# A change to a kernel

A Trainium2 kernel in Tile. Each change is traced through the code before it is run; then its result is given, and at the end why.

## The inputs

From the reference program:

~~~python
D_MODEL = 1024
BATCH = 1
SEQ = 512
DEPTH = 2
CHUNK = 64
N_MIXERS = 2
HEAD_SIZE = 64
N_HEADS = D_MODEL // HEAD_SIZE
D_FF = 4 * D_MODEL
CONV_WIDTH = 3
D_DECAY_LORA = 64
D_AAA_LORA = 64
D_MV_LORA = 32
D_GATE_LORA = 160
N_CONV_LAYERS = (DEPTH + 1) // 2
N_RWKV_LAYERS = DEPTH // 2
N_VRES = max(N_RWKV_LAYERS - 1, 0)
N_MOD = 6
NORM_EPS = 1e-6
GN_EPS = 64e-5
kernel_name = "hybrid_shortconv_rwkv7_adaln_encoder"
_drawn_inputs = setup_inputs
def setup_inputs(seed: int = 0) -> dict:
    key = jax.random.key(seed)
    ks = iter(jax.random.split(key, 40))
    D = D_MODEL
    nrm = lambda shape, s: jax.random.normal(next(ks), shape, jnp.float32) * s
    uni = lambda shape, lo, hi: jax.random.uniform(next(ks), shape, jnp.float32, lo, hi)
    NC, NR, NV = N_CONV_LAYERS, N_RWKV_LAYERS, N_VRES
    return {
        "x": nrm((BATCH, SEQ, D), 1.0),
        "c": nrm((BATCH, D), 1.0),
        "norm_g": 1.0 + nrm((DEPTH, 2, D), 0.05),
        "final_g": 1.0 + nrm((D,), 0.05),
        "ada_w": nrm((DEPTH, D, N_MOD * D), 0.5 * D ** -0.5),
        "ada_b": nrm((DEPTH, N_MOD * D), 0.02),
        "conv_w_in": nrm((NC, D, 3 * D), D ** -0.5),
        "conv_w": nrm((NC, CONV_WIDTH, D), CONV_WIDTH ** -0.5),
        "conv_w_out": nrm((NC, D, D), D ** -0.5),
        "rw_mu": uni((NR, 6, D), 0.0, 1.0),
        "rw_w_rkv": nrm((NR, 3, D, D), D ** -0.5),
        "rw_w_o": nrm((NR, D, D), D ** -0.5),
        "rw_w0": uni((NR, D), -6.5, -1.5),
        "rw_w1": nrm((NR, D, D_DECAY_LORA), D ** -0.5),
        "rw_w2": nrm((NR, D_DECAY_LORA, D), 0.1 * D_DECAY_LORA ** -0.5),
        "rw_a0": nrm((NR, D), 0.1),
        "rw_a1": nrm((NR, D, D_AAA_LORA), D ** -0.5),
        "rw_a2": nrm((NR, D_AAA_LORA, D), 0.1 * D_AAA_LORA ** -0.5),
        "rw_g1": nrm((NR, D, D_GATE_LORA), D ** -0.5),
        "rw_g2": nrm((NR, D_GATE_LORA, D), D_GATE_LORA ** -0.5),
        "rw_k_k": 0.85 + nrm((NR, D), 0.05),
        "rw_k_a": 1.0 + nrm((NR, D), 0.05),
        "rw_r_k": nrm((NR, N_HEADS, HEAD_SIZE), 0.1),
        "rw_ln_w": 1.0 + nrm((NR, D), 0.05),
        "rw_ln_b": nrm((NR, D), 0.02),
        "rw_v0": 1.0 + nrm((NV, D), 0.1),
        "rw_v1": nrm((NV, D, D_MV_LORA), D ** -0.5),
        "rw_v2": nrm((NV, D_MV_LORA, D), 0.1 * D_MV_LORA ** -0.5),
        "mlp_w1": nrm((DEPTH, D, D_FF), D ** -0.5),
        "mlp_w2": nrm((DEPTH, D_FF, D), D_FF ** -0.5),
    }
def setup_inputs(seed=0):
    import zlib
    import numpy as np
    out = dict(_drawn_inputs(seed))
    spreads = {}
    factors = {'rw_w1': 8.0,
     'rw_w2': 8.0,
     'rw_a0': 8.0,
     'rw_a1': 8.0,
     'rw_a2': 8.0,
     'rw_k_k': 3.521,
     'rw_k_a': 3.091,
     'rw_ln_w': 8.0,
     'rw_ln_b': 29.266}
    for name, (base, spread) in spreads.items():
        noise = np.random.default_rng([zlib.crc32(name.encode()), seed]).standard_normal(out[name].shape)
        drawn = base * np.exp(spread * noise) if base else spread * noise
        out[name] = __import__('jax').numpy.asarray(drawn.astype(out[name].dtype))
    for name, factor in factors.items():
        out[name] = (out[name] * factor).astype(out[name].dtype)
    return out
~~~

## The kernel

This version passes the check below.

~~~python
import math
from contextlib import ExitStack
import concourse.bass as bass
import concourse.tile as tile
from concourse import mybir
from concourse.masks import make_identity
from concourse._compat import with_exitstack
F32 = mybir.dt.float32
F32R = mybir.dt.float32r
AF = mybir.ActivationFunctionType
ALU = mybir.AluOpType
PSUM = bass.MemoryType.PSUM
DRAM = bass.MemoryType.DRAM
P = 128
D = 1024
T = 512
KB = D // P
NFF = 4
C0 = math.exp(-0.5)
NBIG, NTMP, NRAW, NCV = 36, 8, 2, 3
NORM_EPS = 1e-6
GN_EPS = 64e-5
VEC = {n: i for i, n in enumerate(
    ["c", "ng00", "ng01", "ng10", "ng11", "fg"]
    + [f"ab{l}{v}" for l in range(2) for v in range(6)]
    + ["cw0", "cw1", "cw2"] + [f"mu{i}" for i in range(6)]
    + ["w0", "a0", "kk", "ka", "rk", "lnw", "lnb"])}
NVEC = len(VEC)
@with_exitstack
def trunk(ctx: ExitStack, tc: tile.TileContext, x_in, vec_in, ada0, ada, cin_a, wmain,
          l1_in, g1_in, l2_in, g2_in, out, stop=None):
    nc = tc.nc
    V, A, G, PE = nc.vector, nc.scalar, nc.gpsimd, nc.tensor
    const = ctx.enter_context(tc.tile_pool(name="const", bufs=1))
    ps = ctx.enter_context(tc.tile_pool(name="ps", bufs=8, space=PSUM))
    dram = ctx.enter_context(tc.tile_pool(name="dram", bufs=1, space=DRAM))
    pool = ctx.enter_context(tc.tile_pool(name="pool", bufs=1))
    cnt = [0]
    def uid():
        cnt[0] += 1
        return cnt[0]
    def bank(shape=(P, T)):
        return ps.tile(list(shape), F32, tag="ps", name=f"ps{uid()}")
    def sm(shape, bufs=2):
        return const.tile(list(shape), F32, tag="s" + "_".join(map(str, shape)), name=f"sm{uid()}", bufs=bufs)
    def big(shape=(P, 2, T), dt=F32R):
        return pool.tile(list(shape), dt, tag="b", name=f"b{uid()}", bufs=NBIG)
    def wtile(shape):
        return pool.tile(list(shape), F32R, tag="w", name=f"w{uid()}", bufs=2 * NCV)
    def tmp(dt=F32):
        return pool.tile([P, T], dt, tag="t", name=f"t{uid()}", bufs=NTMP)
    def pair():
        t = big()
        return t[:, 0], t[:, 1]
    def blocks():
        t = [big(dt=F32) for _ in range(KB // 2)]
        return [t[k // 2][:, k % 2] for k in range(KB)]
    x = blocks()
    vec = const.tile([P, NVEC * KB], F32, name="vec")
    for k in range(KB):
        nc.sync.dma_start(x[k], x_in[:, k * T:(k + 1) * T])
    nc.sync.dma_start(vec, vec_in)
    def vv(n, k=None):
        o = VEC[n] * KB
        return vec[:, o:o + KB] if k is None else vec[:, o + k:o + k + 1]
    ident = const.tile([P, P], F32, name="ident")
    make_identity(nc, ident)
    ones = const.tile([P, P], F32, name="ones")
    G.memset(ones, 1.0)
    epsn = const.tile([P, 1], F32, name="epsn")
    G.memset(epsn, NORM_EPS)
    epsg = const.tile([P, 1], F32, name="epsg")
    G.memset(epsg, GN_EPS)
    cact = const.tile([P, KB], F32, name="cact")
    A.activation(cact, vv("c"), AF.Sigmoid)
    V.tensor_tensor(cact, cact, vv("c"), op=ALU.mult)
    wst = dict(raw={}, cv={}, nraw=0, ncv=0, pos=0)
    NW = wmain.shape[0]
    def split(dst_hi, dst_lo, src, eng=None):
        A.copy(dst_hi, src)
        (eng or V).tensor_tensor(dst_lo, src, dst_hi.bitcast(F32), op=ALU.subtract)
    def raw(src, shape=(P, KB, P)):
        t = pool.tile(list(shape), F32, tag="raw", name=f"raw{uid()}", bufs=NRAW)
        nc.sync.dma_start(t, src)
        return t
    def w_raw(upto):
        while wst["nraw"] < min(upto, NW):
            i = wst["nraw"]
            wst["raw"][i] = raw(wmain[i].rearrange("p (k m) -> p k m", m=P))
            wst["nraw"] += 1
    def w_conv(upto):
        while wst["ncv"] < min(upto, NW):
            i = wst["ncv"]
            w_raw(i + 1)
            hi, lo = wtile((P, KB, P)), wtile((P, KB, P))
            split(hi, lo, wst["raw"].pop(i))
            wst["cv"][i] = (hi, lo)
            wst["ncv"] += 1
    def w_take(n):
        i = wst["pos"]
        wst["pos"] += n
        w_conv(i + n)
        return [wst["cv"].pop(i + q) for q in range(n)]
    def w_ahead():
        w_conv(wst["pos"] + NCV - 1)
        w_raw(wst["pos"] + NCV - 1 + NRAW - 1)
    FULL = slice(0, T)
    HALVES = [slice(0, T // 2), slice(T // 2, T)]
    def passes(dst, whi, wlo, ahi, alo, start, stop):
        PE.matmul(dst, whi, ahi, start=start, stop=False)
        PE.matmul(dst, whi, alo, start=False, stop=False)
        PE.matmul(dst, wlo, ahi, start=False, stop=stop)
    def linear(n, acts, halves=(FULL,)):
        ws = w_take(n)
        pt = [bank() for _ in range(n)]
        for sl in halves:
            for k in range(KB):
                hi, lo = acts[k]
                for i in range(n):
                    passes(pt[i][:, sl], ws[i][0][:, k, :], ws[i][1][:, k, :], hi[:, sl], lo[:, sl],
                           k == 0, k == KB - 1)
        w_ahead()
        return pt
    mods = {(l, v): const.tile([P, KB], F32, name=f"mod{l}{v}") for l in range(2) for v in range(6)}
    ada_units = [(l, v, hc, g) for l in range(2) for v in ((2, 3, 4, 5) if l == 0 else range(6))
                 for hc in range(2) for g in range(4)]
    ast = dict(raw={}, n=0, d=0, acc={})
    def ada_pump(n):
        for _ in range(n):
            if ast["n"] >= len(ada_units):
                return
            while ast["d"] < min(len(ada_units), ast["n"] + 2):
                ast["raw"][ast["d"]] = raw(ada[ast["d"]].rearrange("p (k m) -> p k m", m=T), (P, 2, T))
                ast["d"] += 1
            l, v, hc, g = ada_units[ast["n"]]
            t = ast["raw"].pop(ast["n"])
            if g == 0:
                ast["acc"][hc] = tmp()
            acc = ast["acc"][hc]
            for kk in range(2):
                k = 2 * g + kk
                if k == 0:
                    V.tensor_scalar(acc, t[:, kk], cact[:, k:k + 1], None, op0=ALU.mult)
                else:
                    V.scalar_tensor_tensor(acc, t[:, kk], cact[:, k:k + 1], acc, op0=ALU.mult, op1=ALU.add)
            if hc == 1 and g == 3:
                pt = bank((P, KB))
                for i in range(KB):
                    PE.matmul(pt[:, i:i + 1], ast["acc"][i // 4][:, (i % 4) * P:(i % 4 + 1) * P], ones[:, 0:1],
                              start=True, stop=True)
                V.tensor_tensor(mods[l, v], pt, vv(f"ab{l}{v}"), op=ALU.add)
            ast["n"] += 1
    def ada_until(l, v):
        want = max(i for i, u in enumerate(ada_units) if u[:2] == (l, v)) + 1
        ada_pump(max(0, want - ast["n"]))
    def add_sq(acc, k, sl):
        if k == 0:
            A.activation(acc[:, sl], x[k][:, sl], AF.Square)
        else:
            w = sl.stop - sl.start
            t = tmp()
            A.activation(t[:, :w], x[k][:, sl], AF.Square)
            V.tensor_tensor(acc[:, sl], acc[:, sl], t[:, :w], op=ALU.add)
    def new_acc():
        return tmp()
    def rstd_bcast(acc, sl):
        n = (sl.stop - sl.start) // P
        pt = bank((P, n))
        for i in range(n):
            o = sl.start + i * P
            PE.matmul(pt[:, i:i + 1], acc[:, o:o + P], ones[:, 0:1], start=True, stop=True)
        sd = sm((P, 4))
        A.activation(sd[:, :n], pt, AF.Sqrt, scale=1.0 / D, bias=epsn)
        V.reciprocal(sd[:, :n], sd[:, :n])
        dg = tmp().rearrange("p (n m) -> p n m", m=P)
        V.tensor_tensor(dg[:, :n, :], ident.unsqueeze(1).broadcast_to([P, n, P]),
                        sd[:, :n].unsqueeze(2).broadcast_to([P, n, P]), op=ALU.mult)
        pb = bank((P, n * P))
        PE.matmul(pb, ones, dg[:, :n, :], start=True, stop=True)
        return pb
    def h_block(k, sl, pb, g, sh, hi, lo=None):
        w = sl.stop - sl.start
        t = tmp()
        V.scalar_tensor_tensor(t[:, :w], x[k][:, sl], g[:, k:k + 1], pb, op0=ALU.mult, op1=ALU.mult)
        A.activation(hi[:, sl], t[:, :w], AF.Identity, bias=sh[:, k:k + 1])
        if lo is not None:
            V.scalar_tensor_tensor(lo[:, sl], t[:, :w], sh[:, k:k + 1], hi[:, sl].bitcast(F32),
                                   op0=ALU.add, op1=ALU.subtract)
    class Norm:
        def __init__(self, l, s, acc, split_h=True):
            self.l, self.s, self.acc, self.split_h, self.h = l, s, acc, split_h, None
        def half(self, sl):
            l, s = self.l, self.s
            if self.h is None:
                self.g = const.tile([P, KB], F32, name=f"gs{l}{s}")
                V.scalar_tensor_tensor(self.g, mods[l, 3 * s + 1], 1.0, vv(f"ng{l}{s}"), op0=ALU.add, op1=ALU.mult)
                self.h = [pair() for _ in range(KB)] if self.split_h else blocks()
            pb = rstd_bcast(self.acc, sl)
            for k in range(KB):
                hl = self.h[k] if self.split_h else (self.h[k],)
                h_block(k, sl, pb, self.g, mods[l, 3 * s], *hl)
    class FinalNorm:
        def __init__(self, acc):
            self.acc = acc
        def half(self, sl):
            pb = rstd_bcast(self.acc, sl)
            w = sl.stop - sl.start
            for k in range(KB):
                t = tmp()
                V.scalar_tensor_tensor(t[:, :w], x[k][:, sl], vv("fg", k), pb, op0=ALU.mult, op1=ALU.mult)
                nc.sync.dma_start(out[:, k * T + sl.start:k * T + sl.stop], t[:, :w])
    def dump():
        for k in range(KB):
            nc.sync.dma_start(out[:, k * T:(k + 1) * T], x[k])
    def residual(pt, m, sl, gt):
        V.scalar_tensor_tensor(x[m][:, sl], pt[:, sl], gt[:, m:m + 1], x[m][:, sl], op0=ALU.mult, op1=ALU.add)
    def out_linear(acts, gt, nxt, side=lambda: None):
        for m in range(KB - 2):
            pt = linear(1, acts)[0]
            residual(pt, m, FULL, gt)
            add_sq(nxt.acc, m, FULL)
            side()
        ws = w_take(2)
        pt = [bank(), bank()]
        for sl in HALVES:
            for i in range(2):
                for k in range(KB):
                    passes(pt[i][:, sl], ws[i][0][:, k, :], ws[i][1][:, k, :], acts[k][0][:, sl], acts[k][1][:, sl],
                           k == 0, k == KB - 1)
            for i in range(2):
                residual(pt[i], KB - 2 + i, sl, gt)
                add_sq(nxt.acc, KB - 2 + i, sl)
            if sl.start == 0:
                w_ahead()
            nxt.half(sl)
    def mlp(l, norm, mknext, side=lambda: None):
        gt = mods[l, 5]
        for q in range(NFF):
            hid = []
            while len(hid) < KB:
                first = q == 0 and not hid
                for pt in linear(3 if first else 1, norm.h, HALVES if first else (FULL,)):
                    r = tmp()
                    A.activation(r, pt, AF.Relu)
                    V.tensor_tensor(r, r, r, op=ALU.mult)
                    hid.append(pair())
                    split(*hid[-1], r)
                    side()
            if q < NFF - 1:
                for m in range(KB):
                    residual(linear(1, hid)[0], m, FULL, gt)
                    side()
            else:
                nxt = mknext(new_acc())
                out_linear(hid, gt, nxt, side)
        return nxt
    acc = new_acc()
    for k in range(KB):
        add_sq(acc, k, FULL)
    pb = rstd_bcast(acc, FULL)
    g0 = const.tile([P, KB], F32, name="gs00")
    h = []
    npre = 6
    pts = [bank() for _ in range(npre)]
    for k in range(KB):
        arw = [big((P, KB // 2, 2 * P), F32) for _ in range(2)]
        for i in range(2):
            nc.sync.dma_start(arw[i], ada0[k].rearrange("p (i k m) -> p i k m", i=2, m=2 * P)[:, i])
        wr = big((P, npre * P), F32)
        nc.sync.dma_start(wr, cin_a[k])
        aa = tmp()[:, :2 * P]
        for kk in range(KB):
            src = arw[kk // 4][:, kk % 4]
            if kk == 0:
                V.tensor_scalar(aa, src, cact[:, kk:kk + 1], None, op0=ALU.mult)
            else:
                V.scalar_tensor_tensor(aa, src, cact[:, kk:kk + 1], aa, op0=ALU.mult, op1=ALU.add)
        pm = bank((P, 2))
        for i in range(2):
            PE.matmul(pm[:, i:i + 1], aa[:, i * P:(i + 1) * P], ones[:, 0:1], start=True, stop=True)
        V.tensor_tensor(mods[0, 0][:, k:k + 1], pm[:, 0:1], vv("ab00", k), op=ALU.add)
        V.tensor_tensor(mods[0, 1][:, k:k + 1], pm[:, 1:2], vv("ab01", k), op=ALU.add)
        V.scalar_tensor_tensor(g0[:, k:k + 1], mods[0, 1][:, k:k + 1], 1.0, vv("ng00", k), op0=ALU.add, op1=ALU.mult)
        h.append(pair())
        h_block(k, FULL, pb, g0, mods[0, 0], *h[k])
        whi, wlo = big((P, npre * P)), big((P, npre * P))
        split(whi, wlo, wr, G)
        for i in range(npre):
            passes(pts[i], whi[:, i * P:(i + 1) * P], wlo[:, i * P:(i + 1) * P], *h[k], k == 0, k == KB - 1)
    w_ahead()
    ada_pump(1)
    ob = []
    for j in range(KB):
        pc, pv, pg = pts[3 * j:3 * j + 3] if j < 2 else [linear(1, h)[0] for _ in range(3)]
        cs = tmp()
        A.copy(cs, pc)
        u = tmp()
        V.tensor_tensor(u, cs, pv, op=ALU.mult)
        t = tmp()
        A.activation(t, u, AF.Identity, scale=vv("cw2", j))
        V.scalar_tensor_tensor(t[:, 1:], u[:, :T - 1], vv("cw1", j), t[:, 1:], op0=ALU.mult, op1=ALU.add)
        V.scalar_tensor_tensor(t[:, 2:], u[:, :T - 2], vv("cw0", j), t[:, 2:], op0=ALU.mult, op1=ALU.add)
        V.tensor_tensor(t, t, pg, op=ALU.mult)
        ob.append(pair())
        split(*ob[j], t)
        ada_pump(4)
    ada_until(0, 4)
    n01 = Norm(0, 1, new_acc())
    out_linear(ob, mods[0, 2], n01)
    if stop == "conv":
        return dump()
    n10 = mlp(0, n01, lambda acc: Norm(1, 0, acc, split_h=False), side=lambda: ada_pump(1))
    ada_until(1, 5)
    if stop == "mlp0":
        return dump()
    NCH = T // 64
    h = n10.h
    xs = dram.tile([P, KB, T], F32, name="xs")
    for k in range(KB):
        nc.sync.dma_start(xs[:, k], x[k])
    blk = const.tile([P, P], F32, name="blk")
    G.memset(blk, 0.0)
    G.memset(blk[0:64, 0:64], 1.0)
    G.memset(blk[64:, 64:], 1.0)
    cen = const.tile([P, P], F32, name="cen")
    V.scalar_tensor_tensor(cen, blk, -1.0 / 64, ident, op0=ALU.mult, op1=ALU.add)
    mk = const.tile([P, 2, P], F32, name="mk")
    G.memset(mk, 1.0)
    for i, op in ((0, ALU.is_gt), (1, ALU.is_ge)):
        G.affine_select(out=mk[:, i], in_=mk[:, i], pattern=[[1, P]], compare_op=op, fill=0.0, base=0,
                        channel_multiplier=-1)
    mask = const.tile([P, 2, 64], F32, name="mask")
    V.tensor_copy(mask[0:64], mk[0:64, :, 0:64])
    V.tensor_copy(mask[64:], mk[64:, :, 64:])
    cmask = const.tile([P, T], F32, name="cmask")
    G.memset(cmask, 1.0)
    G.memset(cmask.rearrange("p (c t) -> p c t", t=64)[:, :, 0:1], 0.0)
    omu = const.tile([P, KB], F32, name="omu")
    V.tensor_scalar(omu, vv("mu3"), -1.0, 1.0, op0=ALU.mult, op1=ALU.add)
    oka = const.tile([P, KB], F32, name="oka")
    V.tensor_scalar(oka, vv("ka"), -1.0, 1.0, op0=ALU.mult, op1=ALU.add)
    dh = blocks()
    def diff(k, sl):
        o = 1 if sl.start == 0 else 0
        V.tensor_tensor(dh[k][:, sl.start + o:sl.stop], h[k][:, sl.start + o - 1:sl.stop - 1],
                        h[k][:, sl.start + o:sl.stop], op=ALU.subtract)
        if o:
            A.activation(dh[k][:, 0:1], h[k][:, 0:1], AF.Identity, scale=-1.0)
    def mix(n, k, sl, hi, lo, first=False):
        w = sl.stop - sl.start
        t = tmp()
        if first:
            diff(k, sl)
        if n == 3:
            A.activation(t[:, :w], h[k][:, sl], AF.Identity, scale=omu[:, k:k + 1])
            V.scalar_tensor_tensor(t[:, 1:w], h[k][:, :w - 1], vv("mu3", k), t[:, 1:w], op0=ALU.mult, op1=ALU.add)
        else:
            V.scalar_tensor_tensor(t[:, :w], dh[k][:, sl], vv(f"mu{n}", k), h[k][:, sl], op0=ALU.mult, op1=ALU.add)
        split(hi[:, sl], lo[:, sl], t[:, :w])
    def mixed(n, halves=(FULL,), first=False):
        r = [pair() for _ in range(KB)]
        for sl in halves:
            for k in range(KB):
                mix(n, k, sl, *r[k], first)
        return r
    xk = mixed(2, HALVES, True)
    kb, ar = [], []
    kkps = bank((P, 4, KB, 2))
    while len(kb) < KB:
        for pt in (linear(1, xk) if kb else linear(3, xk, HALVES)):
            j = len(kb)
            kb.append(big(dt=F32))
            ar.append(big(dt=F32))
            A.copy(kb[j][:, 0], pt)
            A.activation(ar[j][:, 0], pt, AF.Identity, scale=vv("kk", j))
            sq = tmp()
            A.activation(sq, pt, AF.Square, scale=vv("kk", j))
            for b in range(4):
                PE.matmul(kkps[:, b, j, :], sq[:, b * P:(b + 1) * P], blk[:, 0:P:64], start=True, stop=True)
    rn = const.tile([P, 4, KB, 2], F32, name="rn")
    A.activation(rn, kkps, AF.Sqrt)
    V.tensor_scalar(rn, rn, 1e-12, None, op0=ALU.max)
    V.reciprocal(rn, rn)
    def narrow(src, ncol, rep):
        hi, lo = big((P, KB, P)), big((P, KB, P))
        for r in range(rep):
            split(hi[:, :, r * ncol:(r + 1) * ncol], lo[:, :, r * ncol:(r + 1) * ncol], src)
        return hi, lo
    l1r = raw(l1_in.rearrange("p (k m) -> p k m", m=P))
    lora = {}
    for n, o in ((1, 0), (4, 64)):
        wt = narrow(l1r[:, :, o:o + 64], 64, 2)
        pt = bank()
        for k in range(KB):
            t = pair()
            mix(n, k, FULL, *t)
            passes(pt, wt[0][:, k], wt[1][:, k], *t, k == 0, k == KB - 1)
        lora[n] = pt
    g1v = g1_in.rearrange("p (k m) -> p k m", m=160)
    ga = narrow(raw(g1v[:, :, 0:128]), 128, 1)
    gbr = raw(g1v[:, :, 128:160], (P, KB, 32))
    gb = narrow(gbr, 32, 4)
    pga, pgb = bank(), bank()
    for k in range(KB):
        t = pair()
        mix(5, k, FULL, *t)
        passes(pga, ga[0][:, k], ga[1][:, k], *t, k == 0, k == KB - 1)
        passes(pgb, gb[0][:, k], gb[1][:, k], *t, k == 0, k == KB - 1)
    def rows(t, r0, src):
        nc.sync.dma_start(t[r0:r0 + src.shape[0]], src)
    w2r, a2r = (pool.tile([P, D], F32, tag="raw", name=f"l2r{i}", bufs=NRAW) for i in range(2))
    for r in range(2):
        rows(w2r, 64 * r, l2_in[0:64])
        rows(a2r, 64 * r, l2_in[64:128])
    w2h, a2h, l2l = big((P, D)), big((P, D)), big((P, D))
    A.copy(w2h, w2r)
    A.copy(a2h, a2r)
    V.tensor_tensor(l2l[0:64], w2r[0:64], w2h[0:64].bitcast(F32), op=ALU.subtract)
    V.tensor_tensor(l2l[64:], a2r[64:], a2h[64:].bitcast(F32), op=ALU.subtract)
    wahl = big()
    wa, aa = wahl[:, 0], wahl[:, 1]
    wt = tmp()
    A.activation(wt, lora[1], AF.Tanh)
    A.copy(wa, wt)
    V.tensor_tensor(wa[64:], wt[64:], wa[64:].bitcast(F32), op=ALU.subtract)
    A.copy(aa, lora[4])
    V.tensor_tensor(aa[0:64], lora[4][0:64], aa[0:64].bitcast(F32), op=ALU.subtract)
    gahl = pair()
    gt_ = tmp()
    A.activation(gt_, pga, AF.Sigmoid)
    split(*gahl, gt_)
    gb3 = tmp(F32R)
    gt_ = tmp()
    A.activation(gt_[0:96], pgb[0:96], AF.Sigmoid)
    A.copy(gb3[0:96], gt_[0:96])
    V.tensor_tensor(gb3[32:64], gt_[32:64], gb3[32:64].bitcast(F32), op=ALU.subtract)
    g2r = raw(g2_in[0:P], (P, D))
    g2h, g2l = big((P, D)), big((P, D))
    split(g2h, g2l, g2r)
    g3r = pool.tile([P, D], F32, tag="raw", name="g3r", bufs=NRAW)
    for r in range(3):
        rows(g3r, 32 * r, g2_in[P:160])
    g3 = big((P, D))
    A.copy(g3[0:96], g3r[0:96])
    V.tensor_tensor(g3[64:96], g3r[64:96], g3[64:96].bitcast(F32), op=ALU.subtract)
    gs = dram.tile([P, KB, T], F32, name="gs")
    for j in range(KB):
        ms = slice(j * P, (j + 1) * P)
        pw, pa = bank(), bank()
        PE.matmul(pw, w2h[:, ms], wa, start=True, stop=False)
        PE.matmul(pw, l2l[0:64, ms], wa[0:64], start=False, stop=True)
        PE.matmul(pa, a2h[:, ms], aa, start=True, stop=False)
        PE.matmul(pa, l2l[64:, ms], aa[64:], start=False, stop=True)
        A.activation(ar[j][:, 1], pw, AF.Sigmoid, bias=vv("w0", j))
        A.activation(kb[j][:, 1], pa, AF.Sigmoid, bias=vv("a0", j))
    for j in range(KB):
        ms = slice(j * P, (j + 1) * P)
        pg = bank()
        passes(pg, g2h[:, ms], g2l[:, ms], *gahl, True, False)
        PE.matmul(pg, g3[0:96, ms], gb3[0:96], start=False, stop=True)
        gt_ = tmp()
        A.copy(gt_, pg)
        nc.sync.dma_start(gs[:, j], gt_)
    eend = []
    TT = [big((P, 16, 64), F32) for _ in range(4)]
    sc1 = dram.tile([P, 64, 64], F32, name="sc1")
    sc2 = dram.tile([2, P, 32, 32], F32, name="sc2")
    for j in range(KB):
        al, e, kt, bt = ar[j][:, 0], ar[j][:, 1], kb[j][:, 0], kb[j][:, 1]
        V.tensor_tensor_scan(e, cmask, e, 0.0, op0=ALU.mult, op1=ALU.add)
        ei = tmp()
        A.activation(ei, e, AF.Exp, scale=C0)
        A.activation(e, e, AF.Exp, scale=-C0)
        eend.append(const.tile([P, NCH], F32, name=f"eend{j}"))
        e3 = e.rearrange("p (c t) -> p c t", t=64)
        A.copy(eend[j], e3[:, :, 63])
        rb = tmp()
        A.copy(rb.rearrange("p (b h m) -> p b h m", b=4, h=2), rn[:, :, j, :].unsqueeze(3).broadcast_to([P, 4, 2, 64]))
        pb = bank()
        for b in range(4):
            PE.matmul(pb[:, b * P:(b + 1) * P], rb[:, b * P:(b + 1) * P], ident, start=True, stop=True)
        V.tensor_tensor(al, al, pb, op=ALU.mult)
        m = tmp()
        A.activation(m, bt, AF.Identity, scale=vv("ka", j), bias=oka[:, j:j + 1])
        V.tensor_tensor(bt, bt, ei, op=ALU.mult)
        V.scalar_tensor_tensor(bt, al, -1.0, bt, op0=ALU.mult, op1=ALU.mult)
        al3 = al.rearrange("p (c t) -> p c t", t=64)
        V.tensor_tensor(al3[:, :, 1:], al3[:, :, 1:], e3[:, :, :63], op=ALU.mult)
        V.tensor_tensor(m, m, ei, op=ALU.mult)
        V.tensor_tensor(kt, kt, m, op=ALU.mult)
        pab = bank((P, NCH, 64))
        for c in range(NCH):
            for hh in range(2):
                hr, cs = slice(64 * hh, 64 * hh + 64), slice(64 * c, 64 * c + 64)
                PE.matmul(pab[hr, c], bt[hr, cs], al[hr, cs], start=True, stop=True)
        o = 8 * (j % 2)
        V.tensor_tensor(TT[j // 2][:, o:o + 8], pab, mask[:, 0].unsqueeze(1).broadcast_to([P, NCH, 64]), op=ALU.mult)
        nc.sync.dma_start(sc1.rearrange("(j g r) s t -> (r s) j g t", j=KB, r=2)[:, j], TT[j // 2][:, o:o + 8])
    xr = mixed(0)
    for j in range(KB):
        V.tensor_tensor(ar[j][:, 1], ar[j][:, 1], linear(1, xr)[0], op=ALU.mult)
    Xs = []
    for q in range(2):
        X = big((P, 32, 32), F32)
        nc.sync.dma_start(X, sc1[:, 32 * q:32 * q + 32, 32 * q:32 * q + 32])
        Xs.append(X)
    tms = [tmp() for _ in range(3)]
    for t in range(30, 0, -1):
        for eng, q, c0, c1, tm in ((V, 0, 0, 32, tms[0]), (V, 1, 0, 24, tms[1]), (G, 1, 24, 32, tms[2])):
            X, c0 = Xs[q], max(c0, t + 1)
            if c0 < c1:
                w = c1 - c0
                tv = tm[:, :t * w].rearrange("p (s c) -> p s c", c=w)
                eng.tensor_tensor(tv, X[:, :t, t:t + 1].broadcast_to([P, t, w]),
                                  X[:, t:t + 1, c0:c1].broadcast_to([P, t, w]), op=ALU.mult)
                eng.tensor_tensor(X[:, :t, c0:c1], X[:, :t, c0:c1], tv, op=ALU.add)
    for q in range(2):
        X = Xs[q]
        G.memset(X.rearrange("p s t -> p (s t)")[:, 0:1024:33], 1.0)
        nc.sync.dma_start(sc2[q], X)
        for par in range(2):
            o = 64 * par + 32 * q
            for g in range(4):
                nc.sync.dma_start(TT[g][o:o + 32, :, 32 * q:32 * q + 32],
                                  sc2[q].rearrange("(g u r) s c -> s r g u c", r=2, g=4)[:, par, g])
    xv = mixed(3)
    vt = blocks()
    for j in range(KB):
        v_last = A.copy(vt[j], linear(1, xv)[0])
    for g in range(4):
        T1 = tmp().rearrange("p (u t) -> p u t", t=32)
        V.transpose(T1, TT[g][:, :, 0:32])
        pw = bank((P, 16, 32))
        for u in range(16):
            for o in (0, 64):
                PE.matmul(pw[o + 32:o + 64, u], TT[g][o:o + 32, u, 32:], T1[o:o + 32, u], start=True, stop=True)
        W1 = tmp().rearrange("p (u t) -> p u t", t=32)
        for o in (0, 64):
            A.copy(W1[o + 32:o + 64], pw[o + 32:o + 64])
        pt = bank((P, 16, 32))
        for u in range(16):
            for o in (0, 64):
                PE.matmul(pt[o:o + 32, u], W1[o + 32:o + 64, u], TT[g][o + 32:o + 64, u, 32:], start=True, stop=True)
        for o in (0, 64):
            A.copy(TT[g][o:o + 32, :, 32:], pt[o:o + 32])
    def rows_of(hh, other=False):
        o = 64 * (hh ^ other)
        return slice(o, o + 64)
    cuts = [slice(64 * c, 64 * c + 64) for c in range(NCH)]
    He, Arb, BK, SV, pY = {}, {}, {}, {}, {}
    ob = [None] * KB
    gate = [v_last]
    def held(ins):
        behind(ins, gate[0])
    def behind(ins, other):
        tc.add_manual_dep(ins.ins, other.ins.name, mybir.DependencyInfo(mybir.DependencyClass.NoSync,
                                                                        mybir.DependencyReason.DATA), reason="slots")
    def group_tiles(g):
        for hh in range(2):
            BK[g, hh] = big((P, 2, NCH, 64), F32)
            SV[g, hh] = big((P, 2, NCH, 64), F32)
            held(G.memset(SV[g, hh][rows_of(hh), :, 0], 0.0))
        Arb[g] = big((P, 2, NCH, 64), F32)
    def prestage(j):
        g, p = j // 2, j % 2
        al, rt, kt, bt = ar[j][:, 0], ar[j][:, 1], kb[j][:, 0], kb[j][:, 1]
        H = He[j], ar[j]
        bo = tmp()
        V.scalar_tensor_tensor(bo, rt, vv("rk", j), kt, op0=ALU.mult, op1=ALU.mult)
        prb = bank((P, NCH, 64))
        for c in range(NCH):
            for hh in range(2):
                r = rows_of(hh)
                PE.matmul(prb[r, c], bt[r, cuts[c]], H[hh][r, 1, cuts[c]], start=True, stop=True)
            if c % 2:
                yield 0.45
        held(V.tensor_tensor(Arb[g][:, p], prb, mask[:, 1].unsqueeze(1).broadcast_to([P, NCH, 64]), op=ALU.mult))
        for q in range(2):
            pk = bank((P, 4, 2, 64))
            for c in range(4):
                for hh in range(2):
                    r = rows_of(hh)
                    cs = cuts[4 * q + c]
                    PE.matmul(pk[rows_of(hh, True), c], kt[r, cs], H[hh][r, :, cs], start=True, stop=True)
                if c % 2:
                    yield 0.67
            for hh in range(2):
                o = rows_of(hh, True)
                dst = H[hh][o].rearrange("p n (c t) -> p n c t", t=64)[:, :, 4 * q:4 * q + 4]
                V.tensor_tensor(dst, pk[o].rearrange("p c n t -> p n c t"),
                                mask[o].unsqueeze(2).broadcast_to([64, 2, 4, 64]), op=ALU.mult)
        kbv = kb[j].rearrange("p n (c t) -> p n c t", t=64)
        V.tensor_tensor(kbv, kbv, eend[j].unsqueeze(1).unsqueeze(3).broadcast_to([P, 2, NCH, 64]), op=ALU.mult)
        for n, src in ((2, vt[j]), (0, bt), (1, kt)):
            pt = bank((P, 4, P))
            for b in range(4):
                if n < 2:
                    PE.transpose(out=pt[:, b], in_=src[:, b * P:(b + 1) * P], identity=ident)
                else:
                    PE.matmul(pt[:, b], src[:, b * P:(b + 1) * P], cen, start=True, stop=True)
            st = tmp().rearrange("p (b f) -> p b f", f=P)
            A.copy(st, pt)
            for hh in range(2):
                dst = (BK if n < 2 else SV)[g, hh][rows_of(hh, n > 0), p].rearrange("p (b r) f -> p b r f", r=2)
                for par in range(2):
                    held(nc.sync.dma_start(dst[:, :, par], st[rows_of(par), :, 64 * hh:64 * hh + 64]))
            yield 0.6 if n < 2 else 0.85
        pbn = bank()
        PE.matmul(pbn, blk, bo, start=True, stop=True)
        V.tensor_tensor(vt[j], vt[j], pbn, op=ALU.mult)
        yield 0.86
    def step(g, c, fill, extra):
        js = (2 * g, 2 * g + 1)
        H = lambda p, hh: He[js[p]] if hh == 0 else ar[js[p]]
        if c == 0:
            for p in range(2):
                pY[js[p]] = bank()
        pt = bank((P, 4, 2, 64))
        for p in range(2):
            for hh in range(2):
                PE.matmul(pt[rows_of(hh), 0, p], H(p, hh)[:, 0, cuts[c]], SV[g, hh][:, p, c], start=True, stop=True)
        W = pool.tile([P, 2, 64], F32, tag="wc", name=f"wc{uid()}", bufs=2)
        wc = V.tensor_copy(W, pt[:, 0])
        if c == 0:
            gate[0] = wc
        UV = pool.tile([P, 2, 2, 64], F32, tag="uv", name=f"uv{uid()}", bufs=3)
        for hh in range(2):
            o = rows_of(hh, True)
            behind(A.copy(UV[o, hh], SV[g, hh][o, :, c]), wc)
        fill(0.45)
        for p in range(2):
            for hh in range(2):
                r = rows_of(hh)
                PE.matmul(pt[r, 1, p], TT[g][r, 8 * p + c], W[r, p], start=True, stop=True)
        V.tensor_copy(UV[0:64, 0], pt[0:64, 1])
        A.copy(UV[64:, 1], pt[64:, 1])
        fill(0.45)
        if c < NCH - 1:
            for p in range(2):
                for hh in range(2):
                    PE.matmul(pt[rows_of(hh), 2, p], BK[g, hh][:, p, c], UV[:, hh, p], start=True, stop=True)
            for p in range(2):
                for hh in range(2):
                    r = rows_of(hh)
                    V.scalar_tensor_tensor(SV[g, hh][r, p, c + 1], SV[g, hh][r, p, c], eend[js[p]][r, c:c + 1],
                                           pt[r, 2, p], op0=ALU.mult, op1=ALU.add)
        for p in range(2):
            for hh in range(2):
                r = rows_of(hh)
                PE.matmul(pY[js[p]][r, cuts[c]], SV[g, hh][:, p, c], H(p, hh)[:, 1, cuts[c]], start=True, stop=False)
                PE.matmul(pY[js[p]][r, cuts[c]], UV[r, hh, p], Arb[g][r, p, c], start=False, stop=True)
        fill(extra)
    def post(j):
        yw, sq, gt_ = tmp(), tmp(), tmp()
        held(nc.sync.dma_start(gt_, gs[:, j]))
        A.activation(sq, pY[j], AF.Square, scale=0.125)
        A.activation(yw, pY[j], AF.Identity, scale=vv("lnw", j))
        yield 0
        pv = bank()
        PE.matmul(pv, blk, sq, start=True, stop=True)
        A.activation(sq, pv, AF.Sqrt, bias=epsg)
        for b in range(4):
            bs = slice(b * P, (b + 1) * P)
            V.reciprocal(sq[:, bs], sq[:, bs])
        V.tensor_tensor(yw, yw, sq, op=ALU.mult)
        V.scalar_tensor_tensor(yw, yw, vv("lnb", j), vt[j], op0=ALU.add, op1=ALU.add)
        V.tensor_tensor(yw, yw, gt_, op=ALU.mult)
        ob[j] = pair()
        split(*ob[j], yw)
        yield 0.86
    def o_part(g, nxt=None):
        ws = w_take(2)
        gt = mods[1, 2]
        def mm(pt, m, sl):
            for i in range(2):
                hi, lo = ob[2 * g + i]
                passes(pt[:, sl], ws[i][0][:, m], ws[i][1][:, m], hi[:, sl], lo[:, sl], i == 0, i == 1)
        last = nxt is not None
        for m in range(KB - 2 * last):
            pt = bank()
            mm(pt, m, FULL)
            residual(pt, m, FULL, gt)
            if last:
                add_sq(nxt.acc, m, FULL)
            yield 1.3
        if last:
            pt = [bank(), bank()]
            for sl in HALVES:
                for i in range(2):
                    mm(pt[i], KB - 2 + i, sl)
                for i in range(2):
                    residual(pt[i], KB - 2 + i, sl, gt)
                    add_sq(nxt.acc, KB - 2 + i, sl)
                if sl.start == 0:
                    w_ahead()
                nxt.half(sl)
        else:
            w_conv(wst["pos"] + 2)
    def chain(*gens):
        for gn in gens:
            yield from gn
    def filler(gens):
        gn, left = chain(*gens), [0.0]
        def fill(budget):
            left[0] += budget
            while left[0] > 0:
                c = next(gn, None)
                if c is None:
                    return
                left[0] -= c
        return fill
    NG = KB // 2
    def begin(g):
        group_tiles(g)
        for p in range(2):
            j = 2 * g + p
            He[j] = big(dt=F32)
            held(nc.sync.dma_start(He[j][0:64], ar[j][0:64]))
    begin(0)
    filler([prestage(0), prestage(1)])(1e9)
    with tc.manual_schedule(engines={mybir.EngineType.PE}):
        for g in range(NG):
            cost, gens = 0.0, []
            if g:
                gens += [post(2 * g - 2), post(2 * g - 1)]
                cost += 1.7
            if g + 1 < NG:
                gens += [prestage(2 * g + 2), prestage(2 * g + 3)]
                cost += 2 * 7.3
            if 0 < g < NG - 1:
                gens += [o_part(g - 1)]
                cost += 10.4
            fill = filler(gens)
            step(g, 0, lambda _: None, 0.0)
            if g + 1 < NG:
                begin(g + 1)
            if g == 1:
                x[:] = blocks()
                for k in range(KB):
                    held(nc.sync.dma_start(x[k], xs[:, k]))
            for c in range(1, NCH):
                step(g, c, fill, max(0.0, cost / (NCH - 1) - 0.9))
            fill(1e9)
        filler([post(KB - 2), post(KB - 1), o_part(NG - 2)])(1e9)
    n11 = Norm(1, 1, new_acc())
    filler([o_part(NG - 1, n11)])(1e9)
    if stop == "rwkv":
        return dump()
    mlp(1, n11, lambda acc: FinalNorm(acc))
    if stop == "mlp1":
        return dump()
_INS = ["x", "vec", "ada0", "ada", "cin_a", "wmain", "l1", "g1", "l2", "g2"]
def _layout(inp):
    import numpy as np
    f = lambda n: np.asarray(inp[n])
    d = {}
    d["x"] = f("x")[0].T.reshape(KB, P, T).transpose(1, 0, 2).reshape(P, KB * T)
    vs = {"c": f("c")[0], "ng00": f("norm_g")[0, 0], "ng01": f("norm_g")[0, 1], "ng10": f("norm_g")[1, 0],
          "ng11": f("norm_g")[1, 1], "fg": f("final_g"),
          "w0": f("rw_w0")[0], "a0": f("rw_a0")[0], "kk": f("rw_k_k")[0], "ka": f("rw_k_a")[0],
          "rk": f("rw_r_k")[0].reshape(-1), "lnw": f("rw_ln_w")[0], "lnb": f("rw_ln_b")[0]}
    for l in range(2):
        for v in range(6):
            vs[f"ab{l}{v}"] = f("ada_b")[l, v * D:(v + 1) * D]
    for i in range(3):
        vs[f"cw{i}"] = f("conv_w")[0, i]
    for i in range(6):
        vs[f"mu{i}"] = f("rw_mu")[0, i]
    d["vec"] = np.concatenate([vs[n].reshape(KB, P).T for n in VEC], axis=1)
    aw = f("ada_w").reshape(2, KB, P, 6, D)
    d["ada0"] = np.stack([aw[0, :, :, 0], aw[0, :, :, 1]], 2).reshape(KB, P, 2, KB, P) \
        .transpose(3, 1, 0, 2, 4).reshape(KB, P, KB * 2 * P)
    un = []
    for l in range(2):
        for v in ((2, 3, 4, 5) if l == 0 else range(6)):
            for hc in range(2):
                for g in range(4):
                    un.append(aw[l, 2 * g:2 * g + 2, :, v, hc * T:(hc + 1) * T].transpose(1, 0, 2).reshape(P, 2 * T))
    d["ada"] = np.stack(un)
    def cols(w):
        m = w.shape[1] // P
        return w.reshape(KB, P, m, P).transpose(2, 1, 0, 3).reshape(m, P, KB * P)
    ci = cols(f("conv_w_in")[0])
    order = [ci[s * KB + j] for j in range(KB) for s in (1, 2, 0)]
    pre = np.stack(order[:6]).reshape(6, P, KB, P)
    d["cin_a"] = pre.transpose(2, 1, 0, 3).reshape(KB, P, 6 * P)
    tiles = order[6:]
    tiles += list(cols(f("conv_w_out")[0]))
    def mlp(l):
        up = cols(f("mlp_w1")[l])
        r = []
        for q in range(NFF):
            r += list(up[q * KB:(q + 1) * KB])
            r += list(cols(f("mlp_w2")[l, q * D:(q + 1) * D]))
        return r
    tiles += mlp(0)
    for i in (1, 0, 2):
        tiles += list(cols(f("rw_w_rkv")[0, i]))
    tiles += list(f("rw_w_o")[0].reshape(KB, P, D))
    tiles += mlp(1)
    d["wmain"] = np.stack(tiles)
    d["l1"] = np.stack([f("rw_w1")[0], f("rw_a1")[0]], 1).reshape(KB, P, 2 * 64).transpose(1, 0, 2).reshape(P, KB * 128)
    d["g1"] = f("rw_g1")[0].reshape(KB, P, 160).transpose(1, 0, 2).reshape(P, KB * 160)
    d["l2"] = np.concatenate([f("rw_w2")[0], f("rw_a2")[0]], 0)
    d["g2"] = f("rw_g2")[0]
    return {k: np.ascontiguousarray(d[k]) for k in _INS}
def kernel(**inputs):
    import numpy as _np
    import concourse.bacc as _bacc
    from concourse.bass_utils import run_bass_kernel_spmd as _run
    nc = _bacc.Bacc("TRN2", target_bir_lowering=False, num_devices=1)
    arrays, args = {}, []
    for n, a in _layout(inputs).items():
        arrays[f"in_{n}"] = a
        args.append(nc.dram_tensor(f"in_{n}", a.shape, mybir.dt.from_np(a.dtype), kind="ExternalInput").ap())
    args.append(nc.dram_tensor("out_0", (P, KB * T), F32, kind="ExternalOutput").ap())
    with tile.TileContext(nc) as tc:
        trunk(tc, *args)
    r = _run(nc, [arrays], core_ids=[0])
    o = r.results[0]["out_0"]
    return _np.ascontiguousarray(o.reshape(P, KB, T).transpose(2, 1, 0).reshape(1, T, D))
~~~

## The check

Each version is built for the chip and then run in the instruction-level simulator with its race detector on. The run must end, and the outputs must be finite and agree with the reference within bounds. A version can fail by a data race, a semaphore race, a deadlock, NaN or inf, wrong values, a read of memory that it has not written, or a refusal by the build. The simulator fills memory that was never written with NaN and refuses most reads of bytes that still belong to an earlier tile. Tile gives a tile its slot at its first write; tiles of one tag take their slots in the order in which the code first writes them, while other ready work may be reordered; a deadlock over slots is found when the kernel is built. The race detector takes semaphore waits and drains, with what follows from them, as order. Queue order serves between TensorE's matmuls and transposes, except in the row-tile case below; on another engine it does not order a compute instruction's write after an earlier compute instruction's read, whatever the distance. It also counts as data races, when nothing orders them, two engines on one PSUM bank and 32-partition quadrant, reads included; two matmuls from different row tiles of one tiling mode into one bank and quadrant; and two Pool instructions in which different Q7 cores both read or both write the same 16 partitions, the cores being counted from each operand's start partition. A wait on an engine's compute instruction covers its earlier compute instructions. Most reads of SBUF or PSUM bytes last written under another tensor's name are refused, padding included.

## Change 1, to the kernel above

~~~diff
--- before.py
+++ after.py
@@ -18,16 +18,17 @@
 NFF = 4
 C0 = math.exp(-0.5)
 NBIG, NTMP, NRAW, NCV = 36, 8, 2, 3
+NPRE = 7
 NORM_EPS = 1e-6
 GN_EPS = 64e-5
 VEC = {n: i for i, n in enumerate(
-    ["c", "ng00", "ng01", "ng10", "ng11", "fg"]
+    ["ng00", "ng01", "ng10", "ng11", "fg"]
     + [f"ab{l}{v}" for l in range(2) for v in range(6)]
     + ["cw0", "cw1", "cw2"] + [f"mu{i}" for i in range(6)]
     + ["w0", "a0", "kk", "ka", "rk", "lnw", "lnb"])}
 NVEC = len(VEC)
 @with_exitstack
-def trunk(ctx: ExitStack, tc: tile.TileContext, x_in, vec_in, ada0, ada, cin_a, wmain,
+def trunk(ctx: ExitStack, tc: tile.TileContext, x_in, vec_in, c_in, ada0, ada, cin_a, wmain,
           l1_in, g1_in, l2_in, g2_in, out, stop=None):
     nc = tc.nc
     V, A, G, PE = nc.vector, nc.scalar, nc.gpsimd, nc.tensor
@@ -60,6 +61,9 @@
     for k in range(KB):
         nc.sync.dma_start(x[k], x_in[:, k * T:(k + 1) * T])
     nc.sync.dma_start(vec, vec_in)
+    cb = const.tile([P, D], F32, name="cb")
+    junk = const.tile([P, D], F32, name="junk")
+    nc.sync.dma_start(cb, c_in.broadcast_to([P, D]))
     def vv(n, k=None):
         o = VEC[n] * KB
         return vec[:, o:o + KB] if k is None else vec[:, o + k:o + k + 1]
@@ -71,9 +75,8 @@
     G.memset(epsn, NORM_EPS)
     epsg = const.tile([P, 1], F32, name="epsg")
     G.memset(epsg, GN_EPS)
-    cact = const.tile([P, KB], F32, name="cact")
-    A.activation(cact, vv("c"), AF.Sigmoid)
-    V.tensor_tensor(cact, cact, vv("c"), op=ALU.mult)
+    A.activation(junk, cb, AF.Sigmoid)
+    V.tensor_tensor(cb, cb, junk, op=ALU.mult)
     wst = dict(raw={}, cv={}, nraw=0, ncv=0, pos=0)
     NW = wmain.shape[0]
     def split(dst_hi, dst_lo, src, eng=None):
@@ -122,33 +125,20 @@
         w_ahead()
         return pt
     mods = {(l, v): const.tile([P, KB], F32, name=f"mod{l}{v}") for l in range(2) for v in range(6)}
-    ada_units = [(l, v, hc, g) for l in range(2) for v in ((2, 3, 4, 5) if l == 0 else range(6))
-                 for hc in range(2) for g in range(4)]
-    ast = dict(raw={}, n=0, d=0, acc={})
+    ada_units = [(l, v, m) for l in range(2) for v in ((2, 3, 4, 5) if l == 0 else range(6)) for m in range(KB)]
+    ast = dict(raw={}, n=0, d=0)
+    def ada_dot(l, v, m, w):
+        V.tensor_tensor_reduce(junk, w, cb, 1.0, vv(f"ab{l}{v}", m), ALU.mult, ALU.add, mods[l, v][:, m:m + 1])
     def ada_pump(n):
         for _ in range(n):
             if ast["n"] >= len(ada_units):
                 return
             while ast["d"] < min(len(ada_units), ast["n"] + 2):
-                ast["raw"][ast["d"]] = raw(ada[ast["d"]].rearrange("p (k m) -> p k m", m=T), (P, 2, T))
+                t = big((P, D), F32)
+                nc.sync.dma_start(t, ada[ast["d"]])
+                ast["raw"][ast["d"]] = t
                 ast["d"] += 1
-            l, v, hc, g = ada_units[ast["n"]]
-            t = ast["raw"].pop(ast["n"])
-            if g == 0:
-                ast["acc"][hc] = tmp()
-            acc = ast["acc"][hc]
-            for kk in range(2):
-                k = 2 * g + kk
-                if k == 0:
-                    V.tensor_scalar(acc, t[:, kk], cact[:, k:k + 1], None, op0=ALU.mult)
-                else:
-                    V.scalar_tensor_tensor(acc, t[:, kk], cact[:, k:k + 1], acc, op0=ALU.mult, op1=ALU.add)
-            if hc == 1 and g == 3:
-                pt = bank((P, KB))
-                for i in range(KB):
-                    PE.matmul(pt[:, i:i + 1], ast["acc"][i // 4][:, (i % 4) * P:(i % 4 + 1) * P], ones[:, 0:1],
-                              start=True, stop=True)
-                V.tensor_tensor(mods[l, v], pt, vv(f"ab{l}{v}"), op=ALU.add)
+            ada_dot(*ada_units[ast["n"]], ast["raw"].pop(ast["n"]))
             ast["n"] += 1
     def ada_until(l, v):
         want = max(i for i, u in enumerate(ada_units) if u[:2] == (l, v)) + 1
@@ -260,38 +250,27 @@
     pb = rstd_bcast(acc, FULL)
     g0 = const.tile([P, KB], F32, name="gs00")
     h = []
-    npre = 6
-    pts = [bank() for _ in range(npre)]
+    pts = [bank() for _ in range(NPRE)]
     for k in range(KB):
-        arw = [big((P, KB // 2, 2 * P), F32) for _ in range(2)]
+        arw = [big((P, D), F32) for _ in range(2)]
         for i in range(2):
-            nc.sync.dma_start(arw[i], ada0[k].rearrange("p (i k m) -> p i k m", i=2, m=2 * P)[:, i])
-        wr = big((P, npre * P), F32)
+            nc.sync.dma_start(arw[i], ada0[k, i])
+        wr = big((P, NPRE * P), F32)
         nc.sync.dma_start(wr, cin_a[k])
-        aa = tmp()[:, :2 * P]
-        for kk in range(KB):
-            src = arw[kk // 4][:, kk % 4]
-            if kk == 0:
-                V.tensor_scalar(aa, src, cact[:, kk:kk + 1], None, op0=ALU.mult)
-            else:
-                V.scalar_tensor_tensor(aa, src, cact[:, kk:kk + 1], aa, op0=ALU.mult, op1=ALU.add)
-        pm = bank((P, 2))
         for i in range(2):
-            PE.matmul(pm[:, i:i + 1], aa[:, i * P:(i + 1) * P], ones[:, 0:1], start=True, stop=True)
-        V.tensor_tensor(mods[0, 0][:, k:k + 1], pm[:, 0:1], vv("ab00", k), op=ALU.add)
-        V.tensor_tensor(mods[0, 1][:, k:k + 1], pm[:, 1:2], vv("ab01", k), op=ALU.add)
+            ada_dot(0, i, k, arw[i])
         V.scalar_tensor_tensor(g0[:, k:k + 1], mods[0, 1][:, k:k + 1], 1.0, vv("ng00", k), op0=ALU.add, op1=ALU.mult)
         h.append(pair())
         h_block(k, FULL, pb, g0, mods[0, 0], *h[k])
-        whi, wlo = big((P, npre * P)), big((P, npre * P))
+        whi, wlo = big((P, NPRE * P)), big((P, NPRE * P))
         split(whi, wlo, wr, G)
-        for i in range(npre):
+        for i in range(NPRE):
             passes(pts[i], whi[:, i * P:(i + 1) * P], wlo[:, i * P:(i + 1) * P], *h[k], k == 0, k == KB - 1)
     w_ahead()
     ada_pump(1)
     ob = []
     for j in range(KB):
-        pc, pv, pg = pts[3 * j:3 * j + 3] if j < 2 else [linear(1, h)[0] for _ in range(3)]
+        pc, pv, pg = [pts[3 * j + i] if 3 * j + i < NPRE else linear(1, h)[0] for i in range(3)]
         cs = tmp()
         A.copy(cs, pc)
         u = tmp()
@@ -303,7 +282,7 @@
         V.tensor_tensor(t, t, pg, op=ALU.mult)
         ob.append(pair())
         split(*ob[j], t)
-        ada_pump(4)
+        ada_pump(3)
     ada_until(0, 4)
     n01 = Norm(0, 1, new_acc())
     out_linear(ob, mods[0, 2], n01)
@@ -749,13 +728,14 @@
     mlp(1, n11, lambda acc: FinalNorm(acc))
     if stop == "mlp1":
         return dump()
-_INS = ["x", "vec", "ada0", "ada", "cin_a", "wmain", "l1", "g1", "l2", "g2"]
+_INS = ["x", "vec", "c", "ada0", "ada", "cin_a", "wmain", "l1", "g1", "l2", "g2"]
 def _layout(inp):
     import numpy as np
     f = lambda n: np.asarray(inp[n])
     d = {}
     d["x"] = f("x")[0].T.reshape(KB, P, T).transpose(1, 0, 2).reshape(P, KB * T)
-    vs = {"c": f("c")[0], "ng00": f("norm_g")[0, 0], "ng01": f("norm_g")[0, 1], "ng10": f("norm_g")[1, 0],
+    d["c"] = f("c")
+    vs = {"ng00": f("norm_g")[0, 0], "ng01": f("norm_g")[0, 1], "ng10": f("norm_g")[1, 0],
           "ng11": f("norm_g")[1, 1], "fg": f("final_g"),
           "w0": f("rw_w0")[0], "a0": f("rw_a0")[0], "kk": f("rw_k_k")[0], "ka": f("rw_k_a")[0],
           "rk": f("rw_r_k")[0].reshape(-1), "lnw": f("rw_ln_w")[0], "lnb": f("rw_ln_b")[0]}
@@ -767,24 +747,17 @@
     for i in range(6):
         vs[f"mu{i}"] = f("rw_mu")[0, i]
     d["vec"] = np.concatenate([vs[n].reshape(KB, P).T for n in VEC], axis=1)
-    aw = f("ada_w").reshape(2, KB, P, 6, D)
-    d["ada0"] = np.stack([aw[0, :, :, 0], aw[0, :, :, 1]], 2).reshape(KB, P, 2, KB, P) \
-        .transpose(3, 1, 0, 2, 4).reshape(KB, P, KB * 2 * P)
-    un = []
-    for l in range(2):
-        for v in ((2, 3, 4, 5) if l == 0 else range(6)):
-            for hc in range(2):
-                for g in range(4):
-                    un.append(aw[l, 2 * g:2 * g + 2, :, v, hc * T:(hc + 1) * T].transpose(1, 0, 2).reshape(P, 2 * T))
-    d["ada"] = np.stack(un)
+    aw = f("ada_w").transpose(0, 2, 1).reshape(2, 6, KB, P, D)
+    d["ada0"] = aw[0, 0:2].transpose(1, 0, 2, 3)
+    d["ada"] = np.concatenate([aw[0, 2:].reshape(4 * KB, P, D), aw[1].reshape(6 * KB, P, D)])
     def cols(w):
         m = w.shape[1] // P
         return w.reshape(KB, P, m, P).transpose(2, 1, 0, 3).reshape(m, P, KB * P)
     ci = cols(f("conv_w_in")[0])
     order = [ci[s * KB + j] for j in range(KB) for s in (1, 2, 0)]
-    pre = np.stack(order[:6]).reshape(6, P, KB, P)
-    d["cin_a"] = pre.transpose(2, 1, 0, 3).reshape(KB, P, 6 * P)
-    tiles = order[6:]
+    pre = np.stack(order[:NPRE]).reshape(NPRE, P, KB, P)
+    d["cin_a"] = pre.transpose(2, 1, 0, 3).reshape(KB, P, NPRE * P)
+    tiles = order[NPRE:]
     tiles += list(cols(f("conv_w_out")[0]))
     def mlp(l):
         up = cols(f("mlp_w1")[l])
~~~

### Trace

1. The diff, hunk by hunk.
 - `NPRE = 7` replaces `npre = 6`. `"c"` leaves `VEC`, so `vec` loses 8 columns. `trunk` gains `c_in`.
 - `cb` and `junk`, `const.tile([P, D], F32)` each, are new; `cb` is loaded by a broadcast DMA. `cact` goes, and silu is now computed on `cb` through `junk`.
 - `ada_units` becomes (l, v, m). `ada_dot` issues one `V.tensor_tensor_reduce` into `mods[l, v][:, m:m + 1]`. The pump loads into tag `b` instead of `raw`; its `tmp` accumulators, matmuls and banks go.
 - The prologue has 7 banks in `pts`, loads `ada0[k, i]`, and drops `aa` and `pm`. `wr`, `whi` and `wlo` widen to 7*P columns.
 - The conv loop picks `pts` by `3 * j + i < NPRE`, and the pump count goes from 4 to 3.
 - `_INS` and `_layout` follow with `c`, transposed `ada`/`ada0`, and `cin_a` and `tiles` cut at 7.

2. Names and arguments. `_INS` reads x, vec, c, ada0, ada, cin_a, wmain. The signature reads `x_in, vec_in, c_in, ada0, ada, cin_a, wmain`. They agree. `vv("c")` has no reader left, since both users were the removed `cact` lines. `c_in` is (1, 1024), and `broadcast_to([P, D])` gives a source with repeated elements. The Trainium skill's DMA page permits a source to repeat; only a repeated destination is a fault.

3. Silu. `A.activation(junk, cb, AF.Sigmoid)` writes all 1024 columns of `junk`, then `V.tensor_tensor(cb, cb, junk, op=ALU.mult)` writes `cb`. Later dots read `cb` and overwrite `junk`. All accesses are on named tiles, so Tile orders them. Both inputs start at partition 0, so there is no quadrant mismatch.

4. The dot's layout. Is the weight at partition p the column m*128 + p? `f("ada_w").transpose(0, 2, 1)` is (2, 6144, 1024), and 6144 = 6*8*128 reshapes to (2, 6, KB, P, D). Row (l, v, m, p) is ada_w[l, :, v*1024 + m*128 + p], which dotted with silu(c) gives the modulation for that channel.
 `ada0 = aw[0, 0:2].transpose(1, 0, 2, 3)` is (KB, 2, P, D), matching `ada0[k, i]`. `ada` has 32 + 48 = 80 rows in the order of `ada_units`. The bias is `vv(f"ab{l}{v}", m)`, a [P, 1] operand serving as the initial value of the add. Each operand is fp32 in SBUF. The values agree; how the builder binds the positional arguments is not printed.

5. Are the mods complete when read? After the prologue the pump has done 1, and after eight j trips 1 + 24 = 25. (0,2) to (0,4) need 24, so `ada_until(0, 4)` adds none. `out_linear` reads mods[0, 2] and `n01` reads mods[0, 3] and mods[0, 4]: written.
 In `mlp(0)`, `gt = mods[0, 5]` needs 32. The eight hidden blocks of q = 0 each call `side()`, giving 33 before the first `residual`. `Norm(1, 0)` needs 48; by its first `half` the count has reached 80, because 25 + 32 + 24 + 6 = 87 calls were made. No unwritten column is read.

6. PSUM. `pb` holds one bank during the prologue and `pts` seven, which is 8 of `bufs=8`. The earlier version had 1 + 6 + 1 for `pm`, also 8. `rstd_bcast`'s first bank ends at the Sqrt, and its slot can be the last of `pts`. No bank is requested inside the loop now.
 For j = 2, `pts[6]` is pc, and two `linear` calls take banks freed by `pb` and `pts[0:6]`. 512 fp32 fill a bank exactly. The prefix covers order[0..6] and `tiles = order[7:]`, so the weights line up.

7. Tag `b`. `wr` is 7*128*4 = 3584 bytes, below 4096. Live in the prologue: x 4, h up to 8, and five per trip with overlap from the next trip, 22 at most if two trips overlap. In the conv loop: 4 + 8 + 8 + 2 prefetch = 22. In the MLP: 4 + 8 + 16 + 2 = 30, and at the close 4 more for `blocks()` while old hidden blocks are gone. With 36 slots there is no evident cycle. The prefetch `big` is written before `hid` of the next call, and its reader depends on `cb`, `vec` and, through `junk`, the earlier dots, not on `hid`.

8. SBUF space. Growth is two 4 KiB tiles, so the sum is formed in bytes per partition. Pool:
 - `b`: 36 * 4096 = 147456
 - `w`: 6 * 4096 = 24576
 - `t`: 8 * 2048 = 16384
 - `raw`: 2 * 4096 = 8192
 - `wc`: 2 * 512 = 1024
 - `uv`: 3 * 1024 = 3072

 Pool total: 200704. Const:
 - `vec`: NVEC = 5 + 12 + 3 + 6 + 7 = 33, times 32 = 1056
 - `ident` and `ones`: 1024
 - `epsn` and `epsg`: 8
 - `cb` and `junk`: 8192
 - `mods`: 12 * 32 = 384
 - four `gs`: 128
 - `sm` (P, 4): 32
 - `blk` 512, `cen` 512, `mk` 1024, `mask` 512, `cmask` 2048: 4608
 - `omu` and `oka`: 64
 - `rn`: 256
 - `eend`: 8 * 32 = 256

 Const total: 16008. The sum is 216712, before any padding of small tiles.

9. Against what limit? The Trainium skill's SBUF page gives 224 KiB active per partition, less 16 KiB of DMA descriptor scratch, about 208 KiB = 212992. The sum is 3720 bytes over.
 Does the old kernel fit the same limit? Remove 8192 and add `cact` 32 and the `c` columns 32: 208584, which is 4408 under. That agrees with its having passed.
 Could any of these tiles share space? Both pools are entered through `ctx.enter_context` at the top and stay open until the kernel ends. Every const tile has its own name, hence its own tag, with `bufs=1`. The late ones (`mk`, `cmask`, `rn`, `eend`) therefore do not reuse `cb` or `junk`. Moving the pump from `raw` to `b` shrinks neither tag, since `raw` still holds (P, KB, P) tiles and `NBIG` stays 36. Nothing in the diff gives back more than 64 bytes.

10. Weighing. Layout, arguments, bank count, slot order and pump counts all close. The one open place is space: the two [P, D] const tiles take 8192 bytes where about 4.3 KiB was free. An overflow is met while allocating, before any instruction runs, and on every schedule. The remaining doubt is whether the allocator's usable size is exactly 212992 bytes. The forecast is that the build refuses the kernel for lack of SBUF space.

Verdict before the run: the build refuses it (chance of passing: 17 in 100).

### Result

The version was refused by the build.

~~~text
ValueError: Not enough space for pool "pool" with 196 kb per partition, max_allocated=0 in MemoryType.SB. There was 192.125 kb per partition left
  Pool allocated at kernel.py:38
  line 791, in kernel: trunk(tc, *args)
~~~

## Trying a fix

Steps 8 and 9 found it: `pool` wants 196 kb, which is step 8's 200704 bytes, and 192.125 kb is left, so 3968 bytes are missing. `junk` alone holds 4096; the dots can write over their spent weight tile, and silu can borrow a `b` tile.

~~~diff
--- before.py
+++ after.py
@@ -63,5 +63,4 @@
     nc.sync.dma_start(vec, vec_in)
     cb = const.tile([P, D], F32, name="cb")
-    junk = const.tile([P, D], F32, name="junk")
     nc.sync.dma_start(cb, c_in.broadcast_to([P, D]))
     def vv(n, k=None):
@@ -76,6 +75,7 @@
     epsg = const.tile([P, 1], F32, name="epsg")
     G.memset(epsg, GN_EPS)
-    A.activation(junk, cb, AF.Sigmoid)
-    V.tensor_tensor(cb, cb, junk, op=ALU.mult)
+    sig = big((P, D), F32)
+    A.activation(sig, cb, AF.Sigmoid)
+    V.tensor_tensor(cb, cb, sig, op=ALU.mult)
     wst = dict(raw={}, cv={}, nraw=0, ncv=0, pos=0)
     NW = wmain.shape[0]
@@ -129,5 +129,5 @@
     ast = dict(raw={}, n=0, d=0)
     def ada_dot(l, v, m, w):
-        V.tensor_tensor_reduce(junk, w, cb, 1.0, vv(f"ab{l}{v}", m), ALU.mult, ALU.add, mods[l, v][:, m:m + 1])
+        V.tensor_tensor_reduce(w, w, cb, 1.0, vv(f"ab{l}{v}", m), ALU.mult, ALU.add, mods[l, v][:, m:m + 1])
     def ada_pump(n):
         for _ in range(n):
~~~

Without `junk`, 196.125 kb should be left for a pool of 196 kb, a margin of 128 bytes. `sig` takes one of 36 `b` slots only until silu ends, and each weight tile has no reader after its dot, so writing it in place loses nothing. The remaining risk is `tensor_tensor_reduce`, which the refused version never ran in the simulator: its positional arguments, a tensor as initial value, and the in-place output. That risk is real but moderate. Chance of passing: 77 in 100.

The patched version passed the check.

The pass confirms that the freed 4096 bytes were enough and that the builder takes the operands of `tensor_tensor_reduce` with `w` as both output and input; the patched version was not run on a chip. The patch cures the overflow and keeps the change's dots and seven banks. It gives up only the weight tile's contents after its dot, which nothing reads. By the counts of steps 7 and 8, `cb` might have moved to tag `b` instead. No run tested the hunks separately.

## Why change 1 failed

A pool needs all its bytes free in every partition when it is allocated, whatever the schedule. The rule comes from the build's message.

Before the change `const` was 8128 bytes smaller: two 4096-byte tiles came in, and 64 bytes went out with `cact` and the `c` columns of `vec`. By the message's count 204864 bytes would then have been left, 4160 more than `pool` needs, which agrees with the earlier kernel's pass.

On a chip. The build refuses this version, so no program exists and nothing reaches a chip.

The trace in hindsight. The forecast was right, by the right cause, and steps 8 and 9 decided it.

Step 9's "3720 bytes over" is low: the message gives 3968. Likewise "4408 under" should be 4160, and step 10's "about 4.3 KiB was free" about 4.06. The missing 248 bytes may lie in the padding that step 8 left out, in other reserved space or in a limit below 212992 bytes; the message does not say which. Step 9's "Every const tile has its own name, hence its own tag, with `bufs=1`" is false of the `sm` tiles, which share one tag with `bufs=2`; step 8 counted those two slots, so the sum is unharmed.

Step 10's doubt about the limit is settled as far as it matters: less was left than needed. The pass of the patched version also supports steps 4 to 7 on layout, pump counts, banks and slots, with one short-lived `b` tile added for silu. The operand binding that step 4 left open rested on unprinted builder code.

To carry over. When a change adds tiles or slots to a pool of a nearly full SBUF, total in bytes per partition all the pools that are open together, padding included, against the usable 208 KiB or so, remembering that tiles moved between tags free nothing while slot counts and largest sizes stay.
